# Normalized hybrid block: causal convolution, windowed pooling, gated branches, output projection

A Trainium2 kernel in Tile, and a series of changes to it. Each change is traced through the code, then its result is given.

The kernel runs a list of units, each a large matrix product over 16 or 8 weight steps; `P` steps use eight products and `S` steps a seven-product scheme. Most fp32 operands are split into a high and a low part: ScalarE writes most of the highs, VectorE the lows, and TensorE sums three products per pair in PSUM. Weights stream by DMA through the three slots of `raw` into the 15 cells of `ring`, while the left operands of `P` and `S` steps stand in `arena`, `last_pair`, `extra` and `side`. Epilogue work waits in `queue` and is taken out about one item per six matmuls, so it falls inside the next unit. `pin` keeps the instructions in program order, the framework adds the semaphores, and several short-lived pools take turns in the little SBUF that the permanent tiles leave.

## The inputs

The reference program's inputs, by name, type and shape:

~~~text
x: float32 [1, 256, 4096]
norm_w: float32 [1, 4096]
w_in: float32 [1, 4096, 20480]
pool_w: float32 [1, 4, 512, 512]
pool_scale: float32 [1, 2048]
conv_w: float32 [1, 3, 2048]
conv_b: float32 [1, 2048]
gate_b: float32 [1, 2, 4096]
w_branch: float32 [1, 2, 2048, 4096]
w_out: float32 [1, 4096, 4096]
final_norm_w: float32 [4096]
~~~

## The kernel

This version passes the check below.

~~~python
from collections import deque
from contextlib import ExitStack
import concourse.bass as bass
import concourse.tile as tile
from concourse import mybir
from concourse._compat import with_exitstack
from concourse.masks import make_identity
F32 = mybir.dt.float32
F32R = mybir.dt.float32r
BF16 = mybir.dt.bfloat16
AF = mybir.ActivationFunctionType
ALU = mybir.AluOpType
P = 128
T = 256
D = 4096
HALF = D // 2
NU = 1024
NH = 512
EPS = 1e-6
WINDOWS = (2, 4, 8, 16)
KB = 256
ND, NS, NB = 8, 6, 2
CELLS = 15
NRAW = 3
AHEAD = 4
TICK = 6
WARM = 18
TAIL = 3
SIX5 = "PPPPPSPSPSPSPSPS"
FIRST = (0, 1, 8, 2, 9, 3, 10, 11, 4, 12, 13, 5, 14, 6, 15, 7)
OPENED = 12
SIX4 = "PPPPSPSPSPSPSPSP"
SEVEN3 = "PPPSPSPSPSPSPSPS"
EIGHT3 = "PPPSPSPSSPSPSSPS"
EIGHT = "PSPSPSPSPSPSPSPS"
NINE = "PSPSPSPSSPSPSSPS"
NINE_A = "PSPSSPSPSSPSPSPS"
NINE_B = "PSPSPSPSSPSSPSPS"
HOST = "PPPBPPMMPSPSSPSSPSS"
OUT3 = "PSPSPSPSPSPSSPPP"
B0 = "PPPPSPSP"
B1 = "PSPSPSPP"
B1_LAST = "PSPPSPPP"
@with_exitstack
def hybrid_block(ctx: ExitStack, tc: tile.TileContext, x, xc, prm, rows_in, w_in, pool_w, w_branch, w_out, out):
    nc = tc.nc
    xf, of = x[0], out[0]
    gate_b, final_w = rows_in[0:2], rows_in[2]
    pin = tc.keep_in_program_order
    def act(dst, src, func=AF.Copy, **kw):
        return pin(nc.scalar.activation(dst, src, func, **kw))
    def tt(dst, a, b, op):
        return pin(nc.vector.tensor_tensor(out=dst, in0=a, in1=b, op=op))
    def mul(dst, a, b):
        return tt(dst, a, b, ALU.mult)
    def add(dst, a, b):
        return tt(dst, a, b, ALU.add)
    def sub(dst, a, b):
        return tt(dst, a, b, ALU.subtract)
    def stt(dst, a, s, b, op0, op1, **kw):
        return pin(nc.vector.scalar_tensor_tensor(out=dst, in0=a, scalar=s, in1=b, op0=op0, op1=op1, **kw))
    def load(dst, src):
        return pin(nc.sync.dma_start(dst, src))
    def feed(dst, src):
        return pin(nc.scalar.dma_start(dst, src))
    def move(dst, src):
        return pin(nc.gpsimd.dma_start(dst, src))
    def gather(dst, src):
        return pin(nc.gpsimd.dma_start(dst, src, accum_op=ALU.add))
    const = ctx.enter_context(tc.tile_pool(name="const", bufs=1))
    PSUM = bass.MemoryType.PSUM
    psum = ctx.enter_context(tc.tile_pool(name="psum", bufs=1, space=PSUM))
    dram = ctx.enter_context(tc.tile_pool(name="dram", bufs=1, space=bass.MemoryType.DRAM))
    def sb(name, shape, dt=F32):
        return const.tile(shape, dt, name=name)
    arena = sb("arena", [P, (4 * ND + 7 * NS + 8 * (NB - 1)) * KB], F32R)
    ring = sb("ring", [P, CELLS, 2, NH], F32R)
    raw = sb("raw", [P, NRAW, 2 * NU])
    E = sb("E", [P, 2, NU])
    Y = sb("Y", [P, 2, NU])
    sa = sb("sa", [P, 8, P])
    ident = sb("ident", [P, P])
    par = sb("par", [P, 112])
    rin = sb("rin", [P, 3])
    rout = sb("rout", [P, 2])
    ssq = sb("ssq", [P, 2, 4])
    ossq = sb("ossq", [P, 2, 5])
    PE_ = [[psum.tile([P, NH], F32, name=f"sums{t}{n}") for n in range(2)] for t in range(2)]
    PF = [psum.tile([P, NH], F32, name=f"shared{i}") for i in range(4)]
    gates_d = dram.tile([2, 4, P, 2, NU], F32, name="gates_d")
    g_d = dram.tile([2, P, 2, NU], F32, name="g_d")
    y_d = dram.tile([2, 2, P, 4, 2, T], F32, name="y_d")
    m_d = dram.tile([4, P, 4, 2, T], F32, name="m_d")
    o_d = dram.tile([3, P, 2, NU], F32, name="o_d")
    xrows = xf.rearrange("(t p) d -> p t d", p=P)
    def norm_col(j):
        return par[:, j:j + 1]
    def tap_col(n, b):
        return par[:, 32 + 16 * n + b:33 + 16 * n + b]
    def bias_col(b):
        return par[:, 80 + b:81 + b]
    def scale_col(b):
        return par[:, 96 + b:97 + b]
    opening = ExitStack()
    ctx.enter_context(opening)
    op = opening.enter_context(tc.tile_pool(name="opening", bufs=1))
    extra = op.tile([P, NS, 2, P], F32R, name="extra")
    bands_open = ExitStack()
    ctx.enter_context(bands_open)
    band_pool = {}
    Q3, Q5, Q6, Q7, A12, A22, A11, A21 = range(8)
    LAST = ("s", NS + NB - 1)
    side = {}
    last_pair = {}
    def open_last(dt):
        stack = ExitStack()
        ctx.enter_context(stack)
        pool = stack.enter_context(tc.tile_pool(name="last", bufs=1, side="right"))
        last_pair.update(stack=stack, tile=pool.tile([P, 8 * KB], dt, name="last_pair"))
    open_last(F32R)
    def place(region):
        kind, i = region
        if kind == "p":
            return 4 * KB * i, 4
        if kind == "q":
            return (4 * ND + 14 + 4 * i) * KB, 4
        if i < NS:
            return (4 * ND + 7 * i) * KB, 7
        return (4 * ND + 7 * NS + 8 * (i - NS)) * KB, 8
    class Operand:
        def __init__(self, kind, region):
            self.o, room = place(region)
            n = 4 if kind == "P" else room
            self.kind, self.region, self.n = kind, region, n
            self.ready = False
        @property
        def view(self):
            n = self.n
            if self.region == LAST:
                q = last_pair["tile"][:, 0:n * KB]
            else:
                q = arena[:, self.o:self.o + n * KB]
            return q.rearrange("p (a o c) -> p a o c", a=2, o=n)
        def standing(self, k, t):
            i = (0 if self.kind == "P" else 4) + {(1, 0): 0, (1, 1): 1, (0, 0): 2, (0, 1): 3}[k, t]
            if i == self.n:
                e = extra[:, self.region[1]]
                return e[:, 0], e[:, 1]
            return self.view[:, 0, i], self.view[:, 1, i]
        def entry(self, i):
            if self.kind == "P":
                s = side["tile"]
                return (s[:, 0, i], s[:, 1, i]) if i < 4 else (self.view[:, 0, i - 4], self.view[:, 1, i - 4])
            return self.view[:, 0, i], self.view[:, 1, i]
    class Ring:
        def __init__(self):
            self.head, self.live = 0, set()
        def alloc(self, n):
            cells = [(self.head + i) % CELLS for i in range(n)]
            if self.live & set(cells):
                return None
            self.live |= set(cells)
            self.head = (self.head + n) % CELLS
            return cells
        def release(self, cell):
            self.live.remove(cell)
    rg = Ring()
    def runs(cells):
        at = 0
        while at < len(cells):
            n = 1
            while at + n < len(cells) and cells[at + n] == cells[at] + n:
                n += 1
            yield slice(at, at + n), slice(cells[at], cells[at] + n)
            at += n
    def highs(cells, src):
        for i, c in runs(cells):
            act(ring[:, c, 0], src[:, i])
    def lows(cells, src):
        for i, c in runs(cells):
            sub(ring[:, c, 1], src[:, i], ring[:, c, 0].bitcast(F32))
    def high(cell, a=0, b=NH):
        return ring[:, cell, 0, a:b]
    def low(cell, a=0, b=NH):
        return ring[:, cell, 1, a:b]
    def quarters(tile_):
        return tile_.rearrange("p a (b c) -> p (a b) c", c=NH)
    class Step:
        def __init__(self, unit, kind, src=None, op=None, **kw):
            self.unit, self.kind, self.src, self.op = unit, kind, src, op
            self.__dict__.update(kw)
            self.raw = None
            self.prepared = False
            self.pre, self.mid = [], []
        def first(self):
            if self.kind == "B":
                return []
            def rounded(cells):
                self.q = self.raw.rearrange("p (i c) -> p i c", i=4)
                self.cells = cells
                if self in steps[:2]:
                    for i in range(4):
                        if self is steps[0] and i == 0:
                            copy(ring[:, cells[0], 0], self.q[:, 0])
                        else:
                            highs(cells[i:i + 1], self.q[:, i:i + 1])
                else:
                    highs(cells, self.q[:, 0:len(cells)])
            return [(3 if self.kind == "S" else 4, None, rounded)]
        def rest(self):
            if self.kind == "P":
                def rests(_):
                    if self in steps[:2]:
                        for i in range(4):
                            if self is steps[0] and i % 2 == 0:
                                x_low(0, 1 - i // 2)
                            lows(self.cells[i:i + 1], self.q[:, i:i + 1])
                    else:
                        lows(self.cells, self.q)
                return [(None, None, rests)] + self.mid
            if self.kind == "S":
                def added(_):
                    q = self.q
                    add(sums[:, 0:2], q[:, 3:4].to_broadcast([P, 2, NH]), q[:, 1:3])
                    lows(self.cells[2:3], q[:, 2:3])
                    add(sums[:, 2], sums[:, 0], q[:, 2])
                    lows(self.cells[0:2], q[:, 0:2])
                    add(sums[:, 3], sums[:, 2], q[:, 0])
                def split(cells):
                    self.sum_cells = cells
                    highs(cells[0:2], sums[:, 0:2])
                    for i in (2, 3):
                        highs(cells[i:i + 1], sums[:, i:i + 1])
                    lows(cells[0:2], sums[:, 0:2])
                    lows(cells[2:4], sums[:, 2:4])
                return [(None, None, added)] + self.mid + [(4, None, split)]
            if self.kind == "B":
                def parts(cells):
                    self.cells = cells
                    highs(cells, quarters(E))
                    lows(cells, quarters(E))
                return [(4, lambda: self.unit.flags.get("base"), parts)]
            def pooled(cells):
                self.pool_cells = cells
                q = quarters(E)[:, 2 * self.g:2 * self.g + 2]
                highs(cells, q)
                lows(cells, q)
            return [(None, None, lambda _: lows(self.cells, self.q)),
                    (2, lambda: self.unit.flags.get(f"pooled{self.g}"), pooled)]
        def groups(self):
            gs = []
            if self is steps[0]:
                for k in (1, 0):
                    for n in (1, 0):
                        cell = self.cells[2 * (1 - k) + 1 - n]
                        h, l = high(cell), low(cell)
                        for i in range(3):
                            for t in range(2):
                                ah, al = self.op.standing(k, t)
                                gs.append([("E", t, n), [((ah, h), (al, h), (ah, l))[i]], ()])
                        gs[-1][2] = [cell]
            elif self.kind == "P":
                for k in (1, 0):
                    for n in reversed(self.halves):
                        cell = self.cells[2 * (1 - k) + 1 - n]
                        for t in self.toks:
                            ah, al = self.op.standing(k, t)
                            gs.append([("E", t, n), [(ah, high(cell)), (ah, low(cell)), (al, high(cell))], ()])
                        if self.final:
                            gs[-1][2] = [cell]
            else:
                d, w = self.cells, self.sum_cells
                prods = {"M1": (A11, d[2], ("F", 0, 0)),
                         "N3": (Q3, d[1], ("E", 0, 0)),
                         "M2": (A12, d[0], ("E", 0, 1)),
                         "N5": (Q5, w[1], ("F", 0, 1)),
                         "N7": (Q7, w[0], ("F", 1, 0)),
                         "N6": (Q6, w[2], ("F", 1, 1)),
                         "N4": (A22, w[3], ("E", 1, 1))}
                order = ("M2", "N3", "N4", "M1", "N7", "N5", "N6") if self.closing else (
                    "M2", "N3", "M1", "N7", "N5", "N6", "N4")
                for nm in order:
                    o, cell, bank = prods[nm]
                    ah, al = self.op.entry(o)
                    mm = [(ah, high(cell)), (ah, low(cell)), (al, high(cell))]
                    gs.append([bank, mm, [cell]])
            return gs
    EB = [("E", t, n) for t in range(2) for n in range(2)]
    FB = [("F", t, n) for t in range(2) for n in range(2)]
    class Join:
        slot, prepared = None, False
    class Unit:
        def __init__(self, name, src, seq, ops, epi, scaled=False, before=None, dst=None):
            self.name, self.scaled, self.before, self.epi, self.dst = name, scaled, before, epi, dst or E
            self.flags = {}
            self.urgent, self.lead = None, 2
            self.pending = deque()
            self.join = Join()
            self.cornered = False
            self.steps = []
            for kind, i in seq:
                self.steps.append(Step(self, kind, src(i), ops[i], toks=(0, 1), halves=(0, 1), final=True,
                                       closing=False))
            self.rotates, self.late = True, False
            self.main = list(self.steps)
            self.main[-1].closing = self.main[-1].kind == "S"
            self.s = any(st.kind == "S" for st in self.steps)
            self.total, self.seen = {}, {}
            for st in self.main:
                if st.kind == "P":
                    for b in EB:
                        self.total[b] = self.total.get(b, 0) + 6
                else:
                    for b in FB + EB:
                        if b != ("E", 1, 0):
                            self.total[b] = self.total.get(b, 0) + 3
        def closed(self, banks):
            return all(self.seen.get(b, 0) == self.total.get(b, 0) for b in banks)
    def bank_of(b):
        kind, t, n = b
        return PF[2 * t + n] if kind == "F" else PE_[t][n]
    def shared(i):
        return PF[i]
    def evacuate(u, t, n):
        kw = dict(scale=rin[:, t:t + 1]) if u.scaled and not u.late else {}
        act(u.dst[:, t, n * NH:(n + 1) * NH], PE_[t][n], **kw)
    CORNER = {("F", 1, 1): 0, ("F", 0, 1): 1, ("F", 0, 0): 2, ("F", 1, 0): 3}
    def copy_corners(u):
        while u.pending and u.join.slot is not None:
            b = u.pending.popleft()
            act(u.join.slot[:, CORNER[b]], bank_of(b))
    def corner_sums(u):
        copy_corners(u)
        if u.cornered or u.pending or u.join.slot is None or not u.closed(FB):
            return
        u.cornered = True
        q = u.join.slot
        add(q[:, 0], q[:, 2], q[:, 0])
        add(q[:, 3], q[:, 0], q[:, 3])
        sub(q[:, 0:2], q[:, 1:2].to_broadcast([P, 2, NH]), q[:, 0::3])
    def combine(u):
        d = u.dst
        if u.s:
            corner_sums(u)
            assert u.cornered
            q = u.join.slot.rearrange("p (n t) c -> p t n c", n=2)
            d4 = d.rearrange("p t (n c) -> p t n c", n=2)
            if u.late:
                for t in range(2):
                    gather(d4[:, t], q[:, t])
            elif u.scaled:
                for t in range(2):
                    stt(d4[:, t], q[:, t], rin[:, t:t + 1], d4[:, t], ALU.mult, ALU.add)
            else:
                add(d4, d4, q)
            u.join.prepared = True
        u.flags["base"] = True
        hush[0] = now[0] + (HUSH if u.late else 0)
        quiet[0] = now[0] + QUIET
        if u.urgent:
            u.urgent()
    def corners(d):
        def q(t, n):
            return d[:, t, n * NH:(n + 1) * NH]
        act(q(0, 1), shared(0))
        add(q(1, 0), q(0, 1), shared(3))
        add(q(1, 1), q(1, 0), shared(2))
        sub(d[:, :, 0:NH], shared(1).rearrange("p (o n) -> p o n", o=1).to_broadcast([P, 2, NH]),
            d[:, 1].rearrange("p (n c) -> p n c", n=2))
    def transposes(src, done):
        items = []
        for j in range(4):
            def f(j=j):
                for i in range(2):
                    for t in range(2):
                        c = (2 * j + i) * P
                        pin(nc.tensor.transpose(shared(j)[:, i * T + t * P:i * T + (t + 1) * P],
                                                src[:, t, c:c + P], ident))
                done(j)
            items.append(f)
        return items
    def pairs(items):
        return [lambda a=a, b=b: (a(), b()) for a, b in zip(items[::2], items[1::2])]
    def put(dst, src):
        for k in range(2):
            move(dst[:, :, 1 - k], src.rearrange("p (q k) t -> p q k t", k=2)[:, :, k])
    def chan(tile_):
        return tile_.rearrange("p a n -> p (a n)").rearrange("p (b t) -> p b t", t=T)
    def bankview(j):
        return shared(j).rearrange("p (b t) -> p b t", t=T)
    def gap(n):
        return [None] * n
    units = []
    x_regions = [("p", i) for i in range(ND)] + [("s", i) for i in range(NS + NB)]
    def make_ops(kinds):
        return [Operand(k, r) for k, r in kinds]
    x_ops = make_ops([("P" if r[0] == "p" else "S", r) for r in x_regions])
    y_ops = [make_ops([("P", ("p", i)) for i in range(6)] + [("S", ("s", i)) for i in (0, 1)]),
             make_ops([("P", r) for r in (("p", 6), ("p", 7), ("q", 0), ("q", 1), ("q", 2))] +
                      [("S", ("s", i)) for i in (6, 4, 5)])]
    m_ops = make_ops([("P" if r[0] == "p" else "S", r) for r in x_regions])
    def sequence(text, np_, total, both):
        text = [c for c in text if c in "PS"]
        ns = text.count("S")
        assert len(text) == total
        ss = list(range(np_, np_ + ns))
        ps = list(range(np_)) + list(range(np_ + ns, total))
        assert total - np_ - ns <= both
        return [(c, (ss if c == "S" else ps).pop(0)) for c in text]
    def seq_x(text):
        if text is FIRST:
            return [("P", i) for i in FIRST]
        if text.count("S") > NS + NB:
            ps, ss = list(range(ND - 1)), list(range(ND, ND + NS + NB)) + [ND - 1]
            return [(c, (ss if c == "S" else ps).pop(0)) for c in text]
        return sequence(text, ND, ND + NS + NB, NB)
    def seq_y(text):
        return sequence(text, 8 - text.count("S"), 8, 0)
    def in_unit(name, col, epi, text, **kw):
        units.append(Unit(name, lambda i: w_in[col // NU, i], seq_x(text), x_ops, epi, scaled=True, **kw))
        units[-1].text = text
        return units[-1]
    def side_items():
        i = ND - 1
        def scaled():
            for k in range(2):
                v = sa[:, 6 - 2 * k:8 - 2 * k]
                act(v, v, scale=norm_col(2 * i + k))
        move(sa[:, 4:].rearrange("p o c -> p (o c)"), xc[i])
        return [scaled, None, lambda: sums_s(sa)] + gap(3) + [
            lambda: act(side["tile"][:, 0], sa[:, 0:4]), None,
            lambda: sub(side["tile"][:, 1], sa[:, 0:4], side["tile"][:, 0].bitcast(F32))]
    def silu_y(late):
        def silu(t):
            act(Y[:, t], Y[:, t], AF.Silu, **(dict(scale=rin[:, t:t + 1]) if late else {}))
        return gap(18 if late else 3) + [lambda: silu(0), None, lambda: silu(1)]
    def rescale(d):
        return gap(18) + [lambda: act(d[:, 0], d[:, 0], scale=rin[:, 0:1]), None,
                          lambda: act(d[:, 1], d[:, 1], scale=rin[:, 1:2])]
    def conv_units(c, first):
        base = 2 * HALF + c * NU
        def b_epi(u):
            def copy(j):
                act(chan(Y)[:, 2 * j:2 * j + 2], bankview(j))
            return gap(6) + transposes(E, copy) + [lambda: move(g_d[c], Y)]
        def c_epi(u):
            def copy(j):
                if j == 3:
                    for i in range(4):
                        act(chan(E)[:, 2 * i:2 * i + 2], bankview(i))
            def taps(j):
                v, y = chan(E)[:, 2 * j:2 * j + 2], chan(Y)
                for i in range(2):
                    b = 2 * j + i
                    kb = 8 * c + b
                    act(y[:, b], v[:, i], AF.Identity, scale=tap_col(2, kb), bias=bias_col(kb))
                for s in (1, 2):
                    for i in range(2):
                        b = 2 * j + i
                        kb = 8 * c + b
                        stt(y[:, b, s:], v[:, i, 0:T - s], tap_col(2 - s, kb), y[:, b, s:], ALU.mult, ALU.add)
            items = gap(6) + pairs(transposes(E, copy)) + gap(1)
            for j, n in enumerate((1, 7, 8, 8)):
                items += gap(n) + [lambda j=j: taps(j)]
            return items + [lambda: move(E, g_d[c])] + gap(6) + [lambda: mul(E, E, Y), lambda: put(y_d[1, c], chan(E))]
        u = in_unit(f"cz{c}", base + 3 * HALF, lambda u: silu_y(u.late) + (gap(4) + side_items() if first else []),
                    FIRST if first else SIX4, dst=Y)
        u.rotates, u.late = first, not first
        in_unit(f"cb{c}", base + HALF, b_epi, NINE_B if c else NINE_A).urgent = lambda: mul(E, E, Y)
        u = in_unit(f"cu{c}", base, lambda u: rescale(Y), EIGHT3, dst=Y)
        u.late, u.rotates = True, False
        in_unit(f"cc{c}", base + 2 * HALF, c_epi, NINE_A).urgent = lambda: mul(E, E, Y)
    def pool_units(c):
        u = in_unit(f"pz{c}", HALF + c * NU, lambda u: silu_y(True) + gap(4) + band_items(c), HOST if c else SIX4, dst=Y)
        u.late, u.rotates = True, False
        in_unit(f"pu{c}", c * NU, lambda u: [], EIGHT).urgent = lambda: None
    def band_items(c):
        if c == 0:
            side["stack"].close()
            pool = bands_open.enter_context(tc.tile_pool(name="bands", bufs=1))
            band_pool.update(cnt=pool.tile([P, 2], F32, name="cnt"),
                             bands=pool.tile([P, 2, T], F32R, name="bands"),
                             edge=pool.tile([P, 2, P], F32R, name="edge"),
                             ic=pool.tile([P, 16], F32, name="ic"))
            for t in range(16):
                pin(nc.gpsimd.memset(band_pool["ic"][:, t:t + 1], 1.0 / (t + 1)))
        cnt, bands, edge = (band_pool[k] for k in ("cnt", "bands", "edge"))
        def scratch(g):
            return sa[:, 4 + 2 * g:6 + 2 * g].rearrange("p o c -> p (o c)")
        def select(q, pattern, base, mult):
            pin(nc.gpsimd.affine_select(out=q, in_=q, pattern=pattern, base=base, channel_multiplier=mult,
                                        compare_op=ALU.is_ge, fill=0.0))
        def trailing():
            for g in range(2):
                w, q = WINDOWS[2 * c + g], scratch(g)[:, 0:P]
                pin(nc.gpsimd.memset(q, 1.0))
                select(q, [[-1, P]], 0, 1)
                select(q, [[1, P]], w - 1, -1)
        def counts():
            for g in range(2):
                pin(nc.vector.tensor_reduce(out=cnt[:, g:g + 1], in_=scratch(g)[:, 0:P], axis=mybir.AxisListType.X,
                                            op=ALU.add))
            pin(nc.vector.tensor_scalar(out=cnt, in0=cnt, scalar1=-1.0, scalar2=None, op0=ALU.mult))
        def leading():
            for g in range(2):
                w, q = WINDOWS[2 * c + g], scratch(g)
                pin(nc.gpsimd.memset(q, 1.0))
                select(q, [[1, T]], 0, -1)
                select(q, [[-1, T]], w - 1, 1)
        def finished():
            for g in range(2):
                w, q = WINDOWS[2 * c + g], scratch(g)
                stt(edge[:, g], ident, -float(w), q[:, 0:P], ALU.mult, ALU.add)
                stt(bands[:, g, 0:P], ident, cnt[:, g:g + 1], q[:, 0:P], ALU.mult, ALU.add)
                pin(nc.vector.tensor_copy(bands[:, g, P:T], q[:, P:T]))
        return [trailing] + gap(4) + [counts, leading] + gap(4) + [finished]
    def band_sums(st):
        c = st.band
        for b in range(8):
            g = b // 4
            o = shared(b // 2)[:, (b % 2) * T:(b % 2 + 1) * T]
            c0, c1 = st.cells[g], st.cells[2 + g]
            ab = (b % 4) * P, (b % 4 + 1) * P
            bands, edge = band_pool["bands"], band_pool["edge"]
            pin(nc.tensor.matmul(o, high(c0, *ab), bands[:, g], start=True, stop=False))
            pin(nc.tensor.matmul(o, low(c0, *ab), bands[:, g], start=False, stop=False))
            pin(nc.tensor.matmul(o[:, P:T], high(c1, *ab), edge[:, g], start=False, stop=False))
            pin(nc.tensor.matmul(o[:, P:T], low(c1, *ab), edge[:, g], start=False, stop=True))
        for q in st.cells:
            rg.release(q)
        e = chan(E)
        for i in range(2):
            w = WINDOWS[2 * c + i]
            for j in (2 * i, 2 * i + 1):
                act(e[:, 2 * j:2 * j + 2], bankview(j), scale=1.0 / w)
                mul(e[:, 2 * j:2 * j + 2, 0:w - 1], bankview(j)[:, :, 0:w - 1],
                    band_pool["ic"][:, None, 0:w - 1].to_broadcast([P, 2, w - 1]))
            st.unit.flags[f"pooled{i}"] = True
    def mix(st):
        g = st.g
        for t in range(2):
            o = shared(2 * g + t)
            for k in range(4):
                ab = (k % 2) * T + t * P, (k % 2) * T + (t + 1) * P
                ah, al = high(st.pool_cells[k // 2], *ab), low(st.pool_cells[k // 2], *ab)
                h, l = high(st.cells[k]), low(st.cells[k])
                for i, (a, b) in enumerate(((ah, h), (ah, l), (al, h))):
                    pin(nc.tensor.matmul(o, a, b, start=(k, i) == (0, 0), stop=(k, i) == (3, 2)))
        for q in st.cells + st.pool_cells:
            rg.release(q)
        cs = slice(g * NH, (g + 1) * NH)
        for t in range(2):
            mul(Y[:, t, cs], shared(2 * g + t), Y[:, t, cs])
        if g == 1:
            c = st.c
            def copy(j):
                for i in range(2):
                    b = 2 * j + i
                    act(chan(E)[:, b], bankview(j)[:, i], scale=scale_col(8 * c + b))
            queue.extend(gap(3) + transposes(Y, copy) + [lambda: put(y_d[0, c], chan(E))])
    def gate_unit(n, c):
        def epi(u):
            def bias(t):
                gather(E[:, t], gate_b[n, None, c * NU:(c + 1) * NU].to_broadcast([P, NU]))
            pause = side_items() + gap(3) if (n, c) == (0, 0) else gap(12)
            return (rescale(E) if u.late else gap(1)) + [lambda: bias(0), lambda: bias(1)] + pause + [
                lambda: act(E[:, 0], E[:, 0], AF.Sigmoid), None,
                lambda: act(E[:, 1], E[:, 1], AF.Sigmoid), lambda: move(gates_d[n, c], E)] + (
                    [lambda: move(Y, gates_d[0, 0])] if (n, c) == (1, 3) else [])
        text = HOST if (n, c) == (0, 0) else SEVEN3 if (n, c) == (1, 3) else NINE
        u = in_unit(f"g{n}_{c}", 6 * HALF + n * D + c * NU, epi, text)
        u.rotates, u.late = False, (n, c) != (1, 3)
    def spare():
        return last_pair["tile"].rearrange("p (a n) -> p a n", a=2)
    def branch_unit(n, c):
        def epi(u):
            if n == 0:
                return gap(8) + [lambda: mul(Y, E, Y)]
            turned = spare() if c < 3 else Y
            def gated():
                mul(E, E, spare())
                if c == 3:
                    last_pair["stack"].close()
                    open_last(F32R)
                    last_pair["again"] = True
            def copy(j):
                act(chan(turned)[:, 2 * j:2 * j + 2], bankview(j))
            def stored():
                put(m_d[c], chan(turned))
                merged[c] = now[0] + STORED
            return [lambda: move(spare(), gates_d[1, c])] + gap(6) + [gated, lambda: add(E, E, Y), None,
                lambda: c < 3 and move(Y, gates_d[0, c + 1])] + gap(3) + pairs(transposes(E, copy)) + [stored]
        text = (B1_LAST if c == 3 else B1) if n else B0
        u = Unit(f"b{n}_{c}", lambda i: w_branch[n, c, i], seq_y(text), y_ops[n], epi)
        u.urgent, u.lead, u.rotates = (lambda: None), 3, False
        units.append(u)
    merged = {}
    def out_unit(c):
        cs = slice(c * NU, (c + 1) * NU)
        def start():
            move(Y[:, 0], final_w[None, cs].to_broadcast([P, NU]))
        def epi(u):
            def row(t):
                gather(E[:, t], xrows[:, t, cs])
            def square(t):
                act(Y[:, 1], E[:, t], AF.Square, accum_out=ossq[:, t, c:c + 1])
            return gap(1) + [lambda: row(0), lambda: row(1)] + gap(14) + [
                lambda: square(0), lambda: square(1),
                lambda: mul(E, E, Y[:, 0:1].to_broadcast([P, 2, NU])), lambda: move(o_d[c], E)]
        text = (SIX5, EIGHT, EIGHT, OUT3)[c]
        units.append(Unit(f"o{c}", lambda i: w_out[c, i], seq_x(text), m_ops, epi, before=start))
    def sums_s(st):
        sub(st[:, Q5], st[:, A21], st[:, A22])
        sub(st[:, Q6], st[:, Q5], st[:, A11])
        sub(st[:, Q7], st[:, A11], st[:, A21])
        add(st[:, Q3], st[:, A12], st[:, Q6])
    def copy(dst, src):
        return pin(nc.vector.tensor_copy(dst, src))
    def x_fill(o, st):
        sums_s(st)
        copy(o.view[:, 0], st[:, 0:o.n])
        sub(o.view[:, 1], st[:, 0:o.n], o.view[:, 0].bitcast(F32))
        o.ready = True
    class Fill:
        def __init__(self, o, src, free, ready):
            self.o, self.free, self.ready, self.src = o, free, ready, src
            self.at = self.st = None
            self.phase = self.due = 0
        def fetch(self, st):
            self.at, self.st = now[0], st
            move(st[:, 4:8].rearrange("p o c -> p (o c)"), self.src)
        def advance(self, force):
            o, q = self.o, self.st[:, 0:self.o.n] if self.o.kind == "S" else self.st[:, 4:8]
            if not force and (now[0] < self.due or (self.phase != 1 and now[0] < quiet[0])):
                return False
            if self.phase == 0 and o.kind == "S":
                sums_s(self.st)
                self.phase, self.due = 1, now[0] + 4
            elif self.phase < 2:
                act(o.view[:, 0], q)
                self.phase, self.due = 2, now[0] + 1
            else:
                sub(o.view[:, 1], q, o.view[:, 0].bitcast(F32))
                o.ready = True
                fills.remove(self)
            return True
    stages = [sa]
    fills = deque()
    now, quiet, hush = [0], [0], [0]
    LANDING, STORED, QUIET, HUSH = 8, 7, 5, 14
    def pop_fill(force=None):
        now[0] += 1
        for f in list(fills):
            if f.at is not None and f.free() and (now[0] >= f.at + LANDING or f.o is force):
                if f.advance(f.o is force):
                    break
        used = [f.st for f in fills if f.at is not None]
        nxt = next((f for f in fills if f.at is None), None)
        if nxt is None or not nxt.ready() or now[0] < hush[0]:
            return
        st = next((q for q in stages if not any(q is u for u in used)), None)
        if st is not None:
            nxt.fetch(st)
    conv_units(0, True)
    conv_units(1, False)
    for c in range(2):
        pool_units(c)
    for c_ in range(4):
        for n_ in range(2):
            gate_unit(n_, c_)
    last_x = units[-1]
    for c in range(4):
        branch_unit(0, c)
        branch_unit(1, c)
    for c in range(4):
        out_unit(c)
    def insert(u, c, owner):
        ms = [Step(owner, "M", pool_w[2 * c + g], g=g, c=c) for g in range(2)]
        main = list(u.main)
        u.steps = [Step(owner, "B", band=c) if k == "B" else ms.pop(0) if k == "M" else main.pop(0)
                   for k in u.text]
    names = {u.name: u for u in units}
    insert(names["pz1"], 0, names["pu0"])
    insert(names["g0_0"], 1, names["pu1"])
    steps = [s for u in units for s in u.steps]
    last = units[-1]
    assert all(s.kind == "P" for s in last.steps[-TAIL:])
    tail = last.steps[-TAIL:]
    for o in x_ops + y_ops[0] + y_ops[1] + m_ops:
        o.left = sum(1 for s in steps if s.op is o)
    def freed(o):
        if o.region == LAST:
            return lambda: "again" in last_pair
        return lambda: all(p.left == 0 for p in o.prev)
    warm = op.tile([P, 2 * P], BF16, name="warm")
    pin(nc.vector.memset(warm, 0.0))
    feed(par, prm)
    make_identity(nc, ident)
    for _ in range(WARM):
        pin(nc.tensor.matmul(shared(3)[:, 0:2 * P], warm[:, 0:P], warm, start=True, stop=True))
    def rstd_of(q, r, name):
        a = q.shape[1]
        m = sb(f"{name}_m", [P, a])
        s = sb(f"{name}_s", [P, a])
        pin(nc.vector.tensor_reduce(out=m, in_=q, axis=mybir.AxisListType.X, op=ALU.add))
        pin(nc.vector.tensor_scalar(out=m, in0=m, scalar1=1.0 / D, scalar2=EPS, op0=ALU.mult, op1=ALU.add))
        act(s, m, AF.Sqrt)
        pin(nc.vector.reciprocal(out=r, in_=s))
        mul(m, m, r)
        stt(m, m, -0.5, r, ALU.mult, ALU.mult)
        stt(r, m, 1.5, r, ALU.add, ALU.mult)
    def fetch_rows(c):
        (move if c else load)(E, xrows[:, :, c * NU:(c + 1) * NU])
    def square(c):
        q = E
        act(q[:, 0], q[:, 0], AF.Square, accum_out=ssq[:, 0, c:c + 1])
        stt(q[:, 1], q[:, 1], 1.0, q[:, 1], ALU.mult, ALU.mult, accum_out=ssq[:, 1, c:c + 1])
    first_order = FIRST
    xt = Y.rearrange("p a n -> p (a n)").rearrange("p (s o c) -> p s o c", s=4, c=P)
    def fetch_x(j):
        q, src = xt[:, j % 4].rearrange("p o c -> p (o c)"), xc[first_order[j]]
        if j:
            load(q, src)
        else:
            load(q[:, 0:2 * P], src[:, 0:2 * P])
            feed(q[:, 2 * P:], src[:, 2 * P:])
    staged = [j for j in range(16) if x_ops[first_order[j]].kind == "S"]
    def x_low(j, k):
        i, s = first_order[j], slice(2 - 2 * k, 4 - 2 * k)
        o = x_ops[i]
        stt(o.view[:, 1, s], xt[:, j % 4, s], norm_col(2 * i + k), o.view[:, 0, s].bitcast(F32),
            ALU.mult, ALU.subtract)
    def x_direct(j):
        i = first_order[j]
        o, q = x_ops[i], xt[:, j % 4]
        for k in (1, 0):
            s = slice(2 - 2 * k, 4 - 2 * k)
            act(o.view[:, 0, s], q[:, s], scale=norm_col(2 * i + k))
        if j:
            for k in (1, 0):
                x_low(j, k)
        o.ready = True
    def x_scale(j):
        i = first_order[j]
        q = xt[:, j % 4]
        for k in range(2):
            act(sa[:, 6 - 2 * k:8 - 2 * k], q[:, 2 - 2 * k:4 - 2 * k], scale=norm_col(2 * i + k))
    def x_sums(j):
        o = x_ops[first_order[j]]
        x_fill(o, sa)
        if o.n == 7:
            e = extra[:, o.region[1]]
            copy(e[:, 0], sa[:, A21])
            sub(e[:, 1], sa[:, A21], e[:, 0].bitcast(F32))
    def item(fn, *args):
        return (None, None, lambda _: fn(*args))
    def before(i, fn, *args):
        steps[i].pre.append(item(fn, *args))
    for j in range(16):
        if j in staged:
            steps[j - 1].mid += [item(x_scale, j), item(x_sums, j)]
        else:
            before(j, x_direct, j)
    for c in range(4):
        before(4 + 3 * c, fetch_rows, c)
        before(6 + 3 * c, square, c)
    def root():
        rstd_of(ssq, rin[:, 0:2], "rin")
        pin(nc.vector.tensor_scalar(out=rin[:, 2:3], in0=rin[:, 1:2], scalar1=-1.0, scalar2=None, op0=ALU.mult))
    steps[15].mid.append(item(root))
    loaded = []
    for v, u in enumerate(units):
        mine = [s for s in u.steps if s.src is not None]
        before_it = units[v - 1] if v else None
        at = 3
        if before_it and before_it.main:
            while before_it.main[len(before_it.main) - 1 - (3 - at)].kind == "P" and at > 1:
                at -= 1
        loaded += mine[:at] + ([before_it.join] if v and before_it.s and before_it.rotates else []) + mine[at:]
    for i, s in enumerate(loaded):
        s.load_index = i
    state = dict(limit=0, nl=0, mm=0, now=0)
    work = deque()
    def lay(i, items):
        work.extend((i, size, guard, fn) for size, guard, fn in items)
    def done(i):
        steps[i].prepared = True
    for i, s in enumerate(steps):
        lay(i, s.pre + s.first() + s.rest() + [(None, None, lambda _, i=i: done(i))])
    queue = deque()
    def issue_load(s):
        i = s.load_index
        r = raw[:, i % NRAW]
        if isinstance(s, Join):
            s.slot = r.rearrange("p (i c) -> p i c", i=4)
            return
        if i < 2:
            for k in range(4):
                load(r[:, k * NH:(k + 1) * NH], s.src[:, k * NH:(k + 1) * NH])
        else:
            load(r, s.src)
        if i + 1 < 16:
            fetch_x(i + 1)
        s.raw = r
    def pump():
        while True:
            moved = False
            nl = state["nl"]
            if nl < len(loaded) and (nl < NRAW or loaded[nl - NRAW].prepared):
                issue_load(loaded[nl])
                state["nl"] += 1
                moved = True
            if work and work[0][0] <= state["limit"]:
                i, size, guard, fn = work[0]
                ready = steps[i].src is None or steps[i].raw is not None
                if ready and (guard is None or guard()):
                    block = rg.alloc(size) if size else True
                    if block is not None:
                        work.popleft()
                        fn(block)
                        moved = True
            if not moved:
                return
    def flush():
        while queue:
            f = queue.popleft()
            if f:
                f()
    def tick():
        if queue:
            f = queue.popleft()
            if f:
                f()
        pop_fill()
    def multiply(u, st, group):
        b, mm, release = group
        ps = bank_of(b)
        for lhs, rhs in mm:
            n = u.seen.get(b, 0)
            pin(nc.tensor.matmul(ps, lhs, rhs, start=n == 0, stop=n == u.total[b] - 1))
            u.seen[b] = n + 1
        for part in release:
            rg.release(part)
        state["mm"] += len(mm)
    def after_group(u, b, st):
        if u is not last:
            if b in u.total and u.closed([b]) and b not in u.flags:
                u.flags[b] = True
                if b[0] == "E":
                    evacuate(u, b[1], b[2])
                else:
                    u.pending.append(b)
        if u.s and u is not last:
            corner_sums(u)
        while state["mm"] >= TICK:
            state["mm"] -= TICK
            tick()
        state["limit"] = state["now"] + min(AHEAD, state["now"] + 1)
        if u.urgent and st is u.steps[-1]:
            state["limit"] = state["now"] + u.lead
        pump()
    fetch_x(0)
    act(ssq[:, 0, 0:1], ident[:, 0:1])
    pump()
    def room(o):
        return range(o.o, o.o + (4 if o.region[0] in "pq" else 7 if o.region[1] < NS else 8) * KB, KB)
    holders = {c: o for o in x_ops for c in room(o)}
    for ops in (y_ops[0], y_ops[1], m_ops):
        for o in ops:
            o.prev = [holders[c] for c in room(o) if c in holders]
        for o in ops:
            holders.update((c, o) for c in room(o))
    def queue_fills():
        for n in range(2):
            for i in [s.op for s in names[f"b{n}_0"].main]:
                j = y_ops[n].index(i)
                fills.append(Fill(i, y_d[n, j // 4][:, j % 4].rearrange("p k t -> p (k t)"), freed(i),
                                  lambda: True))
        for o in [s.op for s in names["o0"].main]:
            j = m_ops.index(o)
            c = j // 4
            fills.append(Fill(o, m_d[c][:, j % 4].rearrange("p k t -> p (k t)"), freed(o),
                              lambda c=c: c in merged and now[0] >= merged[c]))
    def run_step(u, st):
        if st.kind in "BM":
            (band_sums if st.kind == "B" else mix)(st)
            state["mm"] += 10 if st.kind == "B" else 24
            after_group(u, None, st)
            return
        while not st.op.ready:
            pop_fill(st.op)
        gs = st.groups()
        for i, g in enumerate(gs):
            multiply(u, st, g)
            if i == len(gs) - 1:
                st.op.left -= 1
            after_group(u, g[0], st)
    def open_side():
        stack = ExitStack()
        ctx.enter_context(stack)
        pool = stack.enter_context(tc.tile_pool(name="side", bufs=1))
        side.update(stack=stack, tile=pool.tile([P, 2, 4, P], F32R, name="side"))
    for u in units:
        if u.name == "b0_0":
            last_pair["stack"].close()
            open_last(F32)
        if not u.rotates:
            u.join.slot = quarters(Y if u.name[0] == "g" else spare() if u.name[0] == "b" else E)
        if u is names["g1_0"]:
            bands_open.close()
            open_side()
        if u is last_x:
            side["stack"].close()
            more = ctx.enter_context(tc.tile_pool(name="more", bufs=1))
            stages.append(more.tile([P, 8, P], F32, name="sb"))
            queue_fills()
        if u is last:
            break
        for st in u.steps:
            assert st.prepared, (u.name, st.kind)
            run_step(u, st)
            state["now"] += 1
            if state["now"] == OPENED:
                opening.close()
                sums = ctx.enter_context(tc.tile_pool(name="parts", bufs=1)).tile([P, 4, NH], F32, name="parts")
                open_side()
            pump()
            if u.before and st is u.steps[len(u.steps) * 3 // 4]:
                flush()
                u.before()
        flush()
        combine(u)
        queue.extend(u.epi(u))
        pump()
    parked = {}
    def unpark(c):
        i = len(loaded) + c
        parked[c] = raw[:, i % NRAW].rearrange("p (t n) -> p t n", t=2)
        load(parked[c], o_d[c])
    lead = last.steps[:-TAIL]
    combined = False
    for st in lead:
        assert st.prepared, (last.name, st.kind)
        run_step(last, st)
        state["now"] += 1
        pump()
        if st is lead[len(lead) // 2]:
            flush()
            last.before()
        if not combined and last.closed(FB):
            combined = True
            flush()
            rest = sums.rearrange("p (t a) n -> p t (a n)", t=2)
            move(rest, xrows[:, :, 3 * NU:])
            corners(E)
            root_ = sb("root", [P, 1])
            queue.extend([None] * 4 + [lambda: add(E, E, rest), lambda: act(root_, rin[:, 0:1], AF.Sqrt)])
    flush()
    for c in range(3):
        unpark(c)
    def finish_half(t, n):
        cs = slice(n * NH, (n + 1) * NH)
        add(E[:, t, cs], PE_[t][n], E[:, t, cs])
        act(sa[:, 4 * n:4 * n + 4].rearrange("p o c -> p (o c)"), E[:, t, cs], AF.Square,
            accum_out=ossq[:, t, 3 + n:4 + n])
        mul(rest[:, t, cs], E[:, t, cs], Y[:, 0, cs])
    def finish(t):
        r = rout[:, t:t + 1]
        rstd_of(ossq[:, t:t + 1], r, f"rout{t}")
        for c in range(4):
            v = rest[:, t] if c == 3 else parked[c][:, t]
            if c == 1:
                act(v, v, scale=r)
            else:
                pin(nc.vector.tensor_scalar(out=v, in0=v, scalar1=r, scalar2=None, op0=ALU.mult))
        for c in (1, 0, 2, 3):
            v = rest[:, t] if c == 3 else parked[c][:, t]
            queue_ = nc.scalar if c == 1 else nc.sync
            pin(queue_.dma_start(of[t * P:(t + 1) * P, c * NU:(c + 1) * NU], v))
    for t in range(2):
        for ns in ((0, 1),) if t == 0 else ((0,), (1,)):
            for st in tail:
                st.toks, st.halves, st.final = (t,), ns, t == 1
                while not st.op.ready:
                    pop_fill(st.op)
                for g in st.groups():
                    multiply(last, st, g)
            for n in ns:
                finish_half(t, n)
        finish(t)
def kernel(**inputs):
    import numpy as _np
    import concourse.bacc as _bacc
    import concourse.tile as _tile
    from concourse import mybir as _mybir
    from concourse.bass_utils import run_bass_kernel_spmd as _run
    def pairs_of(w):
        k, n = w.shape
        return w.reshape(k // 256, 2, 128, n // 1024, 2, 512)[:, ::-1, :, :, ::-1].transpose(3, 0, 2, 1, 4, 5).reshape(
            n // 1024, k // 256, 128, 2048)
    def channels(a):
        return a.reshape(-1, 128).T
    i = {k: _np.asarray(v) for k, v in inputs.items()}
    x = i["x"]
    data = {
        "x": x,
        "xc": x[0].T.reshape(16, 2, 128, 256)[:, ::-1].transpose(0, 2, 1, 3).reshape(16, 128, 512),
        "params": _np.concatenate([channels(i[k]) for k in ("norm_w", "conv_w", "conv_b", "pool_scale")], axis=1),
        "rows": _np.concatenate([i["gate_b"][0], i["final_norm_w"][None]], axis=0),
        "w_in": pairs_of(i["w_in"][0]),
        "pool_w": i["pool_w"][0].reshape(4, 4, 128, 512).transpose(0, 2, 1, 3).reshape(4, 128, 2048),
        "w_branch": _np.stack([pairs_of(w) for w in i["w_branch"][0]]),
        "w_out": pairs_of(i["w_out"][0]),
    }
    nc = _bacc.Bacc("TRN2", target_bir_lowering=False, num_devices=1)
    arrays, args = {}, []
    for name, a in data.items():
        a = _np.ascontiguousarray(a)
        arrays[f"in_{name}_dram"] = a
        args.append(nc.dram_tensor(f"in_{name}_dram", a.shape, _mybir.dt.from_np(a.dtype), kind="ExternalInput").ap())
    args.append(nc.dram_tensor("out_0_dram", (1, 256, 4096), _mybir.dt.float32, kind="ExternalOutput").ap())
    with _tile.TileContext(nc) as tc:
        hybrid_block(tc, *args)
    r = _run(nc, [arrays], core_ids=[0])
    return r.results[0]["out_0_dram"]
~~~

## The check

Each version is built for the chip and then run in the instruction-level simulator with its race detector on. The run must end, and the outputs must be finite and agree with the reference within bounds. A version can fail by a data race (a PSUM bank conflict among them), a semaphore race, a deadlock, NaN or inf, wrong values, a read of memory that it has not written, or a refusal by the build. The simulator fills memory that was never written with NaN and refuses most reads of bytes that still belong to an earlier tile. Tile gives a tile its slot at its first write; tiles of one tag take their slots in the order in which the code first writes them, while other ready work may be reordered; a deadlock over slots is found when the kernel is built.

## Change 1, to the kernel above

~~~diff
--- before.py
+++ after.py
@@ -421,7 +421,7 @@
         units[-1].text = text
         return units[-1]
     def side_items():
-        i = ND - 1
+        i, q = ND - 1, side["tile"]
         def scaled():
             for k in range(2):
                 v = sa[:, 6 - 2 * k:8 - 2 * k]
@@ -476,7 +476,6 @@
         in_unit(f"pu{c}", c * NU, lambda u: [], EIGHT).urgent = lambda: None
     def band_items(c):
         if c == 0:
-            side["stack"].close()
             pool = bands_open.enter_context(tc.tile_pool(name="bands", bufs=1))
             band_pool.update(cnt=pool.tile([P, 2], F32, name="cnt"),
                              bands=pool.tile([P, 2, T], F32R, name="bands"),
@@ -906,6 +905,8 @@
             open_last(F32)
         if not u.rotates:
             u.join.slot = quarters(Y if u.name[0] == "g" else spare() if u.name[0] == "b" else E)
+        if u is names["pu0"]:
+            side["stack"].close()
         if u is names["g1_0"]:
             bands_open.close()
             open_side()
~~~

The change closes the `side` pool when `pu0` starts instead of in `band_items`, so `bands` opens first, and `side_items` gains an unused local `q`. Two things are to be checked: whether `bands` fits beside `side` and the pools may close in this order, and whether `side["tile"]` exists whenever `side_items` is called.

When `pz0` ends, the open tiles take, per partition, `arena` 82 KiB, `ring` 60, `raw` 24, `E` and `Y` 8 each, `sa` 4, `ident` 0.5, `last_pair` 8, `sums` 8 and `side` 4. That is 206.5 KiB before `par` and the small columns. The Trainium skill's page "SBUF — State Buffer" gives about 208 KiB usable. `queue.extend(u.epi(u))` evaluates `band_items(0)` at once, and the pool `bands` asks for `bands` 2 KiB and `edge` 1 KiB besides `cnt` and `ic`. The new close stands in the next pass of the unit loop, at `pu0`, so `side` is still open. More than 3 KiB must fit into less than 1.5 KiB, whatever the order of closing.

`open_side()` runs at step 12, and the first call of `side_items` follows the 16 steps of `cz0`. The second follows `g0_0`, when the dictionary still has its entry. `q` is unused, and the lambdas look up `side["tile"]` inside `g1_0`, after its `open_side()`. That place holds; pool `bands` has no room.

Verdict: the build refuses it.

Result: the version was refused by the build.

~~~text
ValueError: Not enough space for pool "bands" with 3.09375 kb per partition, max_allocated=0 in MemoryType.SB. There was 0.53125 kb per partition left
  Pool allocated at kernel.py:479
  line 1024, in kernel: hybrid_block(tc, *args)
~~~

## Change 2, to the kernel above

~~~diff
--- before.py
+++ after.py
@@ -476,7 +476,6 @@
         in_unit(f"pu{c}", c * NU, lambda u: [], EIGHT).urgent = lambda: None
     def band_items(c):
         if c == 0:
-            side["stack"].close()
             pool = bands_open.enter_context(tc.tile_pool(name="bands", bufs=1))
             band_pool.update(cnt=pool.tile([P, 2], F32, name="cnt"),
                              bands=pool.tile([P, 2, T], F32R, name="bands"),
~~~

The change drops `side["stack"].close()` from `band_items`, so the first `side` pool stays open when `bands` and later a second `side` are opened. Two things are to be checked: whether SBUF has room for every pool open together from `pz0` onward, and whether each later `entry` read reaches the `side` tile that `side_items` filled.

`arena` holds (32 + 42 + 8) * 256 fp32 words, 82 KiB per partition. `ring` adds 60 KiB, `raw` 24, `E` and `Y` 16 together, `sa` 4, `ident` 0.5, `last_pair` 8 and `sums` 8, so 202.5 KiB stand without `side`. The tile of `open_side()` is 2 * 4 * 128 words, 4 KiB, and no line now closes its stack before `band_items(0)` runs at the end of `pz0`. By the Trainium skill's page "SBUF — State Buffer" about 208 KiB are usable, so under 1.5 KiB remain. `tc.tile_pool(name="bands", bufs=1)` needs 2 KiB for `bands`, 1 KiB for `edge`, and `cnt` and `ic`: it cannot be placed.

The second `open_side()`, at `g1_0`, would lack room too, with 4 KiB more on 206.5. It comes four units later, so `bands` is met first.

`entry` looks up `side["tile"]` when called. Only texts with nine `S` reach it on a `P` operand: `cb`, `cc` and the gates from `g1_0` to `g0_3`. The lambdas of `g0_0` run after the new tile is set, so writer and reader agree there. The build stops at pool `bands`.

Verdict: the build refuses it.

Result: the version was refused by the build.

~~~text
ValueError: Not enough space for pool "bands" with 3.09375 kb per partition, max_allocated=0 in MemoryType.SB. There was 0.53125 kb per partition left
  Pool allocated at kernel.py:479
  line 1022, in kernel: hybrid_block(tc, *args)
~~~

## Change 3, to the kernel above

~~~diff
--- before.py
+++ after.py
@@ -222,17 +222,14 @@
                 def added(_):
                     q = self.q
                     add(sums[:, 0:2], q[:, 3:4].to_broadcast([P, 2, NH]), q[:, 1:3])
-                    lows(self.cells[2:3], q[:, 2:3])
                     add(sums[:, 2], sums[:, 0], q[:, 2])
-                    lows(self.cells[0:2], q[:, 0:2])
                     add(sums[:, 3], sums[:, 2], q[:, 0])
+                    lows(self.cells, q[:, 0:3])
                 def split(cells):
                     self.sum_cells = cells
                     highs(cells[0:2], sums[:, 0:2])
-                    for i in (2, 3):
-                        highs(cells[i:i + 1], sums[:, i:i + 1])
-                    lows(cells[0:2], sums[:, 0:2])
-                    lows(cells[2:4], sums[:, 2:4])
+                    highs(cells[2:4], sums[:, 2:4])
+                    lows(cells, sums)
                 return [(None, None, added)] + self.mid + [(4, None, split)]
             if self.kind == "B":
                 def parts(cells):
~~~

The change moves the `lows` calls in `added` after the three `add` calls, and merges the split `highs` and `lows` calls in `split`. Two things are to be checked: whether `runs` pairs every cell with its own quarter when `cells` wraps around `ring`, and whether `raw` and `sums` hold the values each `lows` reads until it has read them.

`runs` cuts `cells` wherever the next number is not one higher, and yields the slice of positions together with the slice of cells. With 15 cells, `[14, 0, 1]` gives positions 0:1 on cell 14 and 1:3 on cells 0:2, so `lows(self.cells, q[:, 0:3])` takes each cell's own quarter. `highs(cells[2:4], sums[:, 2:4])` cuts list and source alike, and `lows(cells, sums)` has four cells for four quarters. Every cell still gets its high before its low is formed.

The three `add` calls write only `sums`, so `q` is untouched when the later `lows` reads it. `q` lies in a slot of `raw`; `pump` issues the load that reuses the slot only when `loaded[nl - NRAW].prepared` is set, and `done(i)` is the step's last work item, behind `split`. The refill is therefore a later access and waits for the reads.

`sums` is rewritten by the next `S` step's `added`, which stands behind this `split` in the first-in, first-out `work`. The closing `move(rest, ...)` follows `last.closed(FB)`, after every `S` step has been multiplied. Each subtraction keeps its operands.

Verdict: it passes the check.

Result: the version passed the check.

## Change 4, to the kernel above

~~~diff
--- before.py
+++ after.py
@@ -421,15 +421,14 @@
         units[-1].text = text
         return units[-1]
     def side_items():
-        i = ND - 1
+        i, q = ND - 1, side["tile"]
         def scaled():
             for k in range(2):
                 v = sa[:, 6 - 2 * k:8 - 2 * k]
                 act(v, v, scale=norm_col(2 * i + k))
         move(sa[:, 4:].rearrange("p o c -> p (o c)"), xc[i])
         return [scaled, None, lambda: sums_s(sa)] + gap(3) + [
-            lambda: act(side["tile"][:, 0], sa[:, 0:4]), None,
-            lambda: sub(side["tile"][:, 1], sa[:, 0:4], side["tile"][:, 0].bitcast(F32))]
+            lambda: act(q[:, 0], sa[:, 0:4]), None, lambda: sub(q[:, 1], sa[:, 0:4], q[:, 0].bitcast(F32))]
     def silu_y(late):
         def silu(t):
             act(Y[:, t], Y[:, t], AF.Silu, **(dict(scale=rin[:, t:t + 1]) if late else {}))
@@ -906,6 +905,8 @@
             open_last(F32)
         if not u.rotates:
             u.join.slot = quarters(Y if u.name[0] == "g" else spare() if u.name[0] == "b" else E)
+        if u is names["pu0"]:
+            side["stack"].close()
         if u is names["g1_0"]:
             bands_open.close()
             open_side()
~~~

The change binds `side["tile"]` to `q` when `side_items` is called, and adds a second close of the `side` pool at the start of `pu0`, after the one in `band_items`. Two things are to be checked: whether `bands` fits and whose bytes it takes, and whether `q` names the open tile that `entry` reads in both calls of `side_items`.

The diff leaves `side["stack"].close()` in `band_items`, ahead of pool `bands`; the added close at `pu0` finds a stack already unwound. Without `side` the large tiles take 202.5 KiB of the 208 KiB that the Trainium skill's page "SBUF — State Buffer" calls usable, so `bands` fits. Beside `side`'s 4 KiB under 1.5 KiB was free, so the 2 KiB tile `bands` must cover bytes of the first `side` tile. Its first write waits for that tile's release, behind the tile's last access.

After `cz0`, `q` is the open tile. In `g0_0` the call precedes `open_side()` of `g1_0`, so `q` is the first tile again. Its release now waits for the late `act(q[:, 0], sa[:, 0:4])` and `sub`. They need `sums_s(sa)`, which needs `move(sa[:, 4:]...)`. That DMA waits until `finished` has read `sa[:, 4:8]`, and among the instructions of `finished` that read it are the writes of `bands`, which wait for the release. The circle is closed.

`entry` in `g1_0` would also read a second tile that nothing fills, but that lies units behind `finished`.

Verdict: it deadlocks.

Result: the version deadlocked.

~~~text
DeadlockException: Deadlock detected!
  line 1023, in kernel: with _tile.TileContext(nc) as tc:
~~~
